# A change to a kernel

A Trainium2 kernel in raw Bass. Each change is traced through the code before it is run; then its result is given, and at the end why.

## The inputs

From the reference program:

~~~python
D_MODEL = 1024
BATCH = 1
SEQ = 1024
DEPTH = 2
PE_DIM = 256
HEAD_DIM = 64
ROPE_THETA = 10000.0
ATT_WIDTH = 3 * D_MODEL // 8
ATT_HEADS = ATT_WIDTH // HEAD_DIM
Q_RANK = D_MODEL // 4
IDX_HEADS = 8
IDX_DIM = 64
TOPK_MAX = 256
Q_BLOCK = 128
RWKV_WIDTH = 3 * D_MODEL // 8
RWKV_HEADS = RWKV_WIDTH // HEAD_DIM
DECAY_RANK = 64
ICLR_RANK = 64
GATE_RANK = 128
GN_EPS = 64e-5
POOL_WINDOWS = (2, 4, 8, 16)
POOL_WIDTH = D_MODEL - ATT_WIDTH - RWKV_WIDTH
POOL_GROUP = POOL_WIDTH // len(POOL_WINDOWS)
A_SIZES = (Q_RANK, HEAD_DIM, HEAD_DIM, IDX_DIM, IDX_HEADS)
B_SIZES = (RWKV_WIDTH, RWKV_WIDTH, RWKV_WIDTH, DECAY_RANK, ICLR_RANK, GATE_RANK)
A_COLS = sum(A_SIZES)
B_COLS = sum(B_SIZES)
N_IN = A_COLS + B_COLS + POOL_WIDTH
MIX_WIDTH = ATT_WIDTH + RWKV_WIDTH + POOL_WIDTH
D_FF = 4 * D_MODEL
ALPHA = (2 * DEPTH) ** 0.25
BETA = (8 * DEPTH) ** -0.25
LN_EPS = 1e-5
RMS_EPS = 1e-6
kernel_name = 'hymba_dsa_rwkv7_pool_deepnorm'
~~~

The reference program's inputs, by name, type and shape:

~~~text
x: float32 [1, 1024, 1024]
p: float32 [2, 1, 1024, 256]
positions: int32 [1, 1024]
ln_emb_g: float32 [1024]
ln_emb_b: float32 [1024]
w_in: float32 [2, 1024, 2120]
w_uq: float32 [2, 256, 384]
w_uqi: float32 [2, 256, 512]
attn_norm_g: float32 [2, 384]
rwkv_mu: float32 [2, 1408]
rwkv_w0: float32 [2, 384]
rwkv_w2: float32 [2, 64, 384]
rwkv_a0: float32 [2, 384]
rwkv_a2: float32 [2, 64, 384]
rwkv_g2: float32 [2, 128, 384]
rwkv_k_k: float32 [2, 384]
rwkv_k_a: float32 [2, 384]
rwkv_r_k: float32 [2, 6, 64]
rwkv_lnx_g: float32 [2, 384]
rwkv_lnx_b: float32 [2, 384]
pool_w: float32 [2, 4, 64, 64]
pool_scale: float32 [2, 256]
w_out: float32 [2, 1024, 1024]
ln1_g: float32 [2, 1024]
ln1_b: float32 [2, 1024]
mlp_w1: float32 [2, 1024, 4096]
mlp_w2: float32 [2, 4096, 1024]
pe_proj: float32 [2, 256, 1024]
pe_gate: float32 [2, 1024, 1024]
pe_gate_b: float32 [2, 1024]
ln2_g: float32 [2, 1024]
ln2_b: float32 [2, 1024]
~~~

## The kernel

This version passes the check below. Parts that the changes do not touch are left out, as marked.

~~~python
from contextlib import ExitStack
import numpy as np
import concourse.bass as bass
from concourse import mybir
F32 = mybir.dt.float32
F32R = mybir.dt.float32r
I32 = mybir.dt.int32
ALU = mybir.AluOpType
ACT = mybir.ActivationFunctionType
ds = bass.ds
P = 128
DM = 1024
S = 1024
DEPTH = 2
KT = DM // P
HALF = 512
NB = S // P
HD = 64
NH = 6
NP = NH // 2
IH = 8
# ... lines 22 to 33 left out
DECAY = float(np.exp(-0.5))
# ... lines 35 to 41 left out
ZW = 18
CQ0, CQ1, KIK, KIKSW, VAIW, PZ0, PZ1, WA, GL = range(9)
R0, K0, V0 = 9, 12, 15
BR, BK, BV, BW, BG = 0, 3, 6, 9, 10
B_OF = {WA: BW, GL: BG, **{R0 + i: BR + i for i in range(3)}, **{K0 + i: BK + i for i in range(3)},
# ... lines 47 to 66 left out
W_LAYER = ZW + N_WOUT + N_GATE + N_MLP
MLP0 = ZW + N_WOUT + N_GATE
GAP_SLOTS = [(MLP0 - 1 - i) % RING for i in range(GAP)]
assert W_LAYER % RING == 0 and MLP0 % RING == 0 and N_F % RING == 0 and 2 * FT == KT
ATTENTION = [("s", 0), ("s", 1), ("lg", 2), ("lg", 3), ("pt", 0), ("pt", 1), ("pv", 0), ("s", 2), ("pv", 1), ("s", 3),
             ("lg", 4), ("lg", 5), ("pt", 2), ("pt", 3), ("pv", 2), ("s", 4), ("pv", 3), ("s", 5), ("lg", 6), ("lg", 7),
             ("pt", 4), ("pt", 5), ("pv", 4), ("pv", 5), ("fin", 0)]
ROUNDS = TOPK // 8
HEAD_START = 4
TOP_ORDER = [3, 4, 5, 6, 7, 2]
ATT_AT = {b: i for i, b in enumerate([0, 1] + TOP_ORDER)}
SLOT = {b: i % 2 for b, i in ATT_AT.items()}
Z_HALVES = {3: 4, 4: 4, 5: 5, 6: 5, 7: 6, 2: 2}
def attention_items(b, lg=None):
    items = [("lg", lg, 0), ("lg", lg, 1)] if lg else []
    return items + [(what, lg if what == "lg" else b, h) for what, h in ATTENTION if what != "lg" or lg]
def columns(item):
    kind, b, _ = item
    keys = (b + 1) * P
    return {"z": KT * HALF, "lg": keys, "s": keys, "pt": keys // 4, "pv": keys, "iq": 16 * P, "q": 12 * P}.get(kind, 0)
def spread_in(items, extra):
    out, k, done, whole = [], 0, 0, sum(columns(item) for item in items)
    for item in items:
        while k < len(extra) and (2 * k + 1) * whole <= 2 * done * len(extra):
            out.append(extra[k])
            k += 1
# ... lines 93 to 98 stand in the diff
    z = early + [item for item in z if item not in early]
    first, second, last = TOP_ORDER[0], TOP_ORDER[1], TOP_ORDER[-1]
    plan = z[:4] + [("iq", first, 0), z[4], ("q", 0, 0)] + z[5:7]
# ... lines 102 to 108 stand in the diff
    for b in TOP_ORDER:
        items = attention_items(before[b], after.get(b))
        n = Z_HALVES[b]
        items = [z[at]] + spread_in(items, z[at + 1:at + n - 1]) + [z[at + n - 1]]
        at += n
        if after.get(b) in after:
# ... lines 115 to 125 stand in the diff
        self.full, self.free = full, free
        self.n = len(uses)
        self.at = {u: i for i, u in enumerate(uses)}
        loud = [u for u in uses if u not in silent]
        self.n_full = len(loud)
        self.at_full = {u: i for i, u in enumerate(loud)}
        assert len(self.at) == self.n
    def before(self, turn, use):
        return turn * self.n + (self.at[use] + 1)
    def written(self, turn, use):
        return turn * self.n_full + (self.at_full[use] + 1)
    def read(self, turn, use):
        return turn * self.n + (self.at[use] + 2)
def trunk(nc, xT, pT, pos, w_in, w_uq, w_lr, w_pool, w_out, w_gate, w_pe, w_1, w_2, par, emb, con1, con2, out):
    cs_dram = nc.dram_tensor("cs_scratch", (2, P, S), F32, kind="Internal").ap()
    with ExitStack() as ctx:
        def sb(name, shape, scope=ctx, dt=F32):
            return scope.enter_context(nc.sbuf_tensor(name, shape, dt))
        def sem(name):
            return ctx.enter_context(nc.semaphore(name))
# ... lines 146 to 151 left out
        def par_col(name, i):
            return PAR[:, PCOL[name] + i:PCOL[name] + i + 1]
        ident, block_ones, mean_ones, causal = cc("ident"), cc("block"), cc("mean"), cc("causal")
# ... lines 155 to 167 left out
        BZ = sb("BZ", [P, 11, S])
# ... lines 169 to 173 left out
        VT = sb("VT", [P, NB, 72], m)
        IW = sb("IW", [P, NB, IH], m)
        UQ = sb("UQ", [P, 14, 2, P], m)
        SC = sb("SC", [P, 2, S], m)
        WK = sb("WK", [P, 2, S], m)
        R = sb("R", [P, 2, S], m)
# ... lines 180 to 187 left out
        SM = sb("SM", [P, NB, NH], m)
# ... lines 189 to 255 left out
        BK_ = [banks[0][:, :], banks[1][:, :], banks[2][:, :], banks[3][:, :], wide1[:, 0:HALF], wide1[:, HALF:],
               wide2[:, 0:HALF], wide2[:, HALF:]]
        WIDE = [wide1, wide2]
        NARROW = [BK_[2], BK_[3]]
        w_landed = [sem(f"w_landed{i}") for i in range(RING)]
        w_used = sem("w_used")
        tables_landed, uqi_landed, uq_landed = sem("tables_landed"), sem("uqi_landed"), sem("uq_landed")
        par_landed, dup_landed, rwkv_landed, pe_landed = (
            sem(n) for n in ("par_landed", "dup_landed", "rwkv_landed", "pe_landed"))
        x_landed = [sem(f"x_landed{i}") for i in range(2)]
        pos_landed, con_landed, cs_stored, out_stored = (
            sem(n) for n in ("pos_landed", "con_landed", "cs_stored", "out_stored"))
        met = sem("met")
        passed = sem("passed")
# ... lines 270 to 272 left out
        cos_ready, cs_ready = sem("cos_ready"), sem("cs_ready")
        ln_sq_later = sem("ln_sq_later")
        ln_mu, ln_xc, ln_sq, ln_sqf, ln_var, ln_std, ln_xn, ln_out = (
            sem(n) for n in ("ln_mu", "ln_xc", "ln_sq", "ln_sqf", "ln_var", "ln_std", "ln_xn", "ln_out"))
        plan = mix_plan()
        wide_uses, narrow_uses = ([], []), []
        for kind, b, h in plan:
            if kind in ("lg", "s", "pt"):
                wide_uses[h % 2].append((kind, b, h))
            elif kind == "rms":
                for c in range(3):
                    wide_uses[c % 2].append(("o", c))
            elif kind in ("vt", "iq", "q") or (kind == "pv" and h == 0):
                narrow_uses.append((kind, b))
# ... lines 287 to 296 stand in the diff
        prep_seq = [("n", 0), ("a", 0), ("e", 0), ("a", 1), ("e", 1), ("a", 2), ("e", 2)] + \
                   [("w", i) for i in range(3)] + [("p", i) for i in range(2)]
        for n, u in enumerate(prep_seq):
            for hf in range(2):
                prep_uses[2 * (n % 2) + hf].append(u)
        prep = [Bank(sem(f"prep_full{i}"), sem(f"prep_free{i}"), prep_uses[i]) for i in range(4)]
        prep_no = {u: n % 2 for n, u in enumerate(prep_seq)}
        tanh_done, key_sq, key_norm = (sem(n) for n in ("tanh_done", "key_sq", "key_norm"))
# ... lines 305 to 315 left out
        rb = [Bank(sem(f"rw_full{i}"), sem(f"rw_free{i}"), loop_uses[i]) for i in range(8)]
        px_ones, exps_ready, v_staged, r_copied, tilde_ready, masked, decay_used, seeds_ready = (
            sem(n) for n in ("px_ones", "exps_ready", "v_staged", "r_copied", "tilde_ready", "masked", "decay_used",
# ... lines 319 to 335 left out
        post_full, post_vector, post_scalar = (sem(n) for n in ("post_full", "post_vector", "post_scalar"))
        y_rstd = sem("y_rstd")
        y_sq, y_scaled, y_affine, bonus_in, bonus_half = (
            sem(n) for n in ("y_sq", "y_scaled", "y_affine", "bonus_in", "bonus_half"))
        def post_bank(use, hf):
            return BK_[2 * (post_seq.index(use) % 4) + hf]
        def post_written(e, L, use, hf):
            e.wait_ge(post_full, L * (2 * len(post_seq)) + (2 * post_seq.index(use) + hf + 1))
        def post_read(e, L, use, hf):
            order, count = (by_vector, post_vector) if use in by_vector else (by_scalar, post_scalar)
            e.wait_ge(count, L * (2 * len(order)) + (2 * order.index(use) + hf + 1))
        N_DENSE = FT + KT
        D_USES = (N_WOUT + KT + FB * N_DENSE) // 2
        d_full = [sem(f"d_full{i}") for i in range(4)]
        d_free = [sem(f"d_free{i}") for i in range(4)]
        pe_full = [sem(f"pe_full{i}") for i in range(4)]
        pe_free = [sem(f"pe_free{i}") for i in range(4)]
        gate_ready, relu_h, square_ready, high_ready, low_ready, w_high = (
            sem(n) for n in ("gate_ready", "relu_h", "square_ready", "high_ready", "low_ready", "w_high"))
        w_low, high_x, low_x = sem("w_low"), sem("high_x"), sem("low_x")
        m_high, m_low = sem("m_high"), sem("m_low")
# ... lines 357 to 372 left out
        def settle(e):
            e.sem_inc(passed, 1)
# ... lines 375 to 381 left out
        def _(e):
            e.dma_start(C1[:, :], con1).then_inc(con_landed, 16)
            e.dma_start(EMB[:, :], emb).then_inc(con_landed, 16)
            e.dma_start(BZ[:, 0, :].bitcast(I32), pos.broadcast_to([P, S])).then_inc(pos_landed, 16)
# ... lines 386 to 396 left out
            with e.Fori(0, DEPTH) as L:
# ... lines 398 to 406 left out
                for hf in range(2):
                    e.wait_ge(kik_done, L * 2 + (hf + 1))
# ... lines 409 to 425 left out
                for i in range(ZW + RING, MLP0 - GAP):
                    weight_block(L, i)
                    if i == ZW + N_WOUT + 1:
                        e.wait_ge(d_full[3], L * D_USES + N_WOUT // 2)
                        settle(e)
# ... lines 431 to 442 left out
        def _(e):
# ... lines 444 to 453 left out
                        e.matmul(BK_[6 + hf], mean_ones, SQ[:, 2 * hf + kt % 2, :], start=kt == 0, stop=kt == KT - 1)\
                         .then_inc(ln_sqf, 1)
            e.sem_inc(w_used, RING)
            for b in zbank + wide + [narrow] + prep + rb:
# ... lines 458 to 464 stand in the diff
            def ring_wait(L, i):
                e.wait_ge(w_landed[i % RING], L * landed_per_layer(i % RING) + landed_before(i))
            def z_half(L, i, hf):
# ... lines 468 to 471 left out
                e.wait_ge(zbank[hf].free, zbank[hf].before(L, i))
# ... lines 473 to 476 left out
                mm.then_inc((zbank[0].full, w_used)[hf], 1)
# ... lines 478 to 486 left out
            def logits(L, b, h):
                n, w, lo = (b + 1) * P, h % 2, HD * (h % 2)
                if h == 0:
                    e.wait_ge(narrow.free, narrow.read(L, ("iq", b)))
                e.wait_ge(wide[w].free, wide[w].before(L, ("lg", b, h)))
                for c in range(0, n, HALF):
                    c1 = min(n, c + HALF)
                    mm = e.matmul(WIDE[w][:, c:c1], IQ[lo:lo + HD, h // 2, :], IK2[lo:lo + HD, c:c1],
                                  start=True, stop=True)
                mm.then_inc(wide[w].full, 1)
            def attention(L, what, b, h):
                n, w, lo = (b + 1) * P, h % 2, HD * (h % 2)
                if what == "s":
                    if h == 0:
                        e.wait_ge(narrow.free, narrow.read(L, ("q", b)))
                    e.wait_ge(wide[w].free, wide[w].before(L, (what, b, h)))
# ... lines 503 to 506 left out
                    mm.then_inc(wide[w].full, 1)
                elif what == "pt":
                    e.wait_ge(wide[w].free, wide[w].before(L, (what, b, h)))
                    e.wait_ge(probs_ready, L * (NB * NH) + (ATT_AT[b] * NH + h + 1))
                    for kt in range(b + 1):
                        mm = e.transpose(WIDE[w][:, kt * P:(kt + 1) * P], PB[:, w, kt * P:(kt + 1) * P], ident)
                    mm.then_inc(wide[w].full, 1)
                else:
                    if h == 0:
                        e.wait_ge(narrow.free, narrow.before(L, ("pv", b)))
                    e.wait_ge(wide[w].free, wide[w].read(L, ("pt", b, h)))
# ... lines 518 to 523 left out
            def was_read(T, bank, use):
                e.wait_ge(rb[bank].free, rb[bank].read(T, use))
# ... lines 526 to 712 left out
            with e.Fori(0, DEPTH) as L:
                for kind, b, h in plan:
                    if kind == "z":
                        z_half(L, b, h)
                    elif kind == "iq":
# ... lines 718 to 720 left out
                        if b in (TOP_ORDER[0], NB // 2):
                            hf = b // (NB // 2)
                            e.wait_ge(zbank[hf].free, zbank[hf].read(L, CQ1))
# ... lines 724 to 728 left out
                    elif kind == "vt":
                        e.wait_ge(zbank[b].free, zbank[b].read(L, VAIW))
# ... lines 731 to 739 left out
                    elif kind == "rms":
                        e.wait_ge(rms_done, L + 1)
                        for c in range(3):
                            w = c % 2
                            e.wait_ge(wide[w].free, wide[w].before(L, ("o", c)))
                            for t in range(NB):
                                mm = e.transpose(WIDE[w][:, t * P:(t + 1) * P], OT[:, t, 2 * c:2 * c + 2, :], ident)
                            mm.then_inc(wide[w].full, 1)
# ... lines 748 to 839 left out
        def _(e):
            def layer_norm(u, gain=None, offset=None, dst=None, high=None, between=None):
# ... lines 842 to 851 left out
                for n in range(2 * KT):
                    hf, kt = n // KT, n % KT
                    if high is not None:
                        e.wait_ge(ln_out, u * 16 + (n + 1))
                        e.activation(high[:, kt, hs(hf)], Y[:, kt, hs(hf)], ACT.Copy).then_inc(high_x, 1)
                    else:
                        e.wait_ge(ln_xn, u * 16 + (n + 1))
                        e.activation(dst[:, kt, hs(hf)], Y[:, kt, hs(hf)], ACT.Identity, bias=offset(kt),
                                     scale=gain(kt)).then_inc(ln_out, 1)
            def tables():
# ... lines 862 to 865 left out
                for j in range(2):
                    e.wait_ge(cos_ready, j + 1)
                    e.dma_start(cs_dram[j], BZ[:, 4 + j, :]).then_inc(cs_stored, 16)
# ... lines 869 to 871 left out
            def attention(L, what, b, h):
                n, w, seq = (b + 1) * P, h % 2, ATT_AT[b] * NH + h
                if what == "s":
                    e.wait_ge(max_ready, L * (NB * NH) + (seq + 1))
                    e.activation(PB[:, w, 0:n], PB[:, w, 0:n], ACT.Exp, bias=NM[:, b, h:h + 1],
                                 scale=HD ** -0.5, accum_out=SM[:, b, h:h + 1]).then_inc(probs_ready, 1)
                else:
                    e.wait_ge(wide[w].full, wide[w].written(L, (what, b, h)))
                    if seq >= 2:
                        e.wait_ge(pv_done, L * (NB * NH) + (seq - 1))
                    e.activation(PT[:, w, 0:b + 1, :], WIDE[w][:, 0:n].rearrange("p (k q) -> p k q", q=P),
                                 ACT.Copy).then_inc(wide[w].free, 1)
            def exps(t):
                sl = tile_columns(t)
                for p in range(NP):
                    e.activation(PX[:, p, :, 1:CH + 1], LP[:, p, sl].rearrange("p (c t) -> p c t", c=2), ACT.Exp,
                                 scale=-DECAY).then_inc(exps_ready, 1)
                e.activation(PI[:, :, :], LP[:, :, sl], ACT.Exp, scale=DECAY).then_inc(exps_ready, 1)
            def stage_v(t):
                e.activation(VS[:, :, :], BZ[:, BV:BV + 3, tile_columns(t)], ACT.Copy).then_inc(v_staged, 1)
            def rwkv_tile(T, t, more):
                def copy(bank, use, dst, src):
                    e.wait_ge(rb[bank].full, rb[bank].written(T, use))
                    e.activation(dst, src, ACT.Copy).then_inc(rb[bank].free, 1)
# ... lines 896 to 901 left out
                e.activation(GT[:, :, :], AR[:, :, 1, :], ACT.Copy).then_inc(r_copied, 1)
# ... lines 903 to 925 left out
                sl = tile_columns(t)
                for c in range(2):
                    e.wait_ge(rb[4 + c].full, rb[4 + c].written(T, f"Y{c}"))
                    e.activation(LP[:, :, sl][:, :, chunk(c)],
                                 BK_[4 + c][:, 3 * HD:6 * HD].rearrange("p (a t) -> p a t", a=3), ACT.Copy)\
                     .then_inc(rb[4 + c].free, 1)
            with e.Fori(0, DEPTH) as L:
                for kind, b, h in plan:
                    if kind == "z" and b not in (KIK, KIKSW):
                        if b in (CQ0, CQ1):
                            dst = A3[:, b - CQ0, :]
                        elif b == VAIW:
                            dst = PT[:, 0, :, :].rearrange("p k q -> p (k q)")
                        elif b in (PZ0, PZ1):
                            dst = PZ[:, b - PZ0, :]
                        else:
                            dst = BZ[:, B_OF[b], :]
                        if h == 0:
                            e.wait_ge(zbank[0].full, zbank[0].written(L, b))
                        else:
                            e.wait_ge(w_used, L * W_LAYER + (RING + b + 1))
                        e.activation(dst[:, hs(h)], BK_[h], ACT.Copy).then_inc(zbank[h].free, 1)
# ... lines 948 to 955 stand in the diff
                        e.wait_ge(par_landed, L * 16 + 16)
                        e.wait_ge(sumsq_ready, L + 1)
                        e.activation(SD[:, :], SS[:, :], ACT.Sqrt, bias=RMS_EPS, scale=1.0 / (NH * HD))\
                         .then_inc(rms_std, 1)
                        for c in range(3):
                            w = c % 2
                            e.wait_ge(wide[w].full, wide[w].written(L, ("o", c)))
                            e.activation(A3[:, c, :], WIDE[w][:, :], ACT.Copy, scale=par_col("ag", c))\
                             .then_inc(wide[w].free, 1)
                meet(e, L, 0)
                for i in range(NP):
                    for hf in range(2):
                        e.activation(T1[:, i, hs(hf)], BZ[:, BK + i, hs(hf)], ACT.Square, scale=par_col("kk", i))\
                         .then_inc(key_sq, 1)
                e.activation(BZ[0:HD, BW, :], BZ[0:HD, BW, :], ACT.Tanh).then_inc(tanh_done, 1)
                for what, i in prep_seq:
# ... lines 972 to 974 left out
                    for hf in range(2):
# ... lines 976 to 978 left out
                        if what == "w":
                            ins = e.activation(LP[:, i, hs(hf)], ps, ACT.Sigmoid, bias=par_col("w0", i))
                        elif what == "a":
                            ins = e.activation(KA[:, i, hs(hf)], ps, ACT.Sigmoid, bias=par_col("a0", i))
                        elif what == "n":
# ... lines 984 to 1006 left out
                for i in range(NP):
                    e.wait_ge(y_scaled, L * 3 + (i + 1))
                    e.activation(LP[:, i, :], LP[:, i, :], ACT.Identity, bias=par_col("lb", i),
                                 scale=par_col("lg", i)).then_inc(y_affine, 1)
                meet(e, L, 2)
                def split_high(L, i, f=0):
# ... lines 1013 to 1023 left out
                    e.activation(WH[:, split_seq(i) % 2, :, :], WR[:, i % RING, :, :], ACT.Copy).then_inc(w_high, 1)
                split_high(L, ZW)
                for kt in range(KT):
                    e.activation(MH[:, kt, :], mixed[kt], ACT.Copy).then_inc(m_high, 1)
# ... lines 1028 to 1032 left out
                for mt in range(KT):
                    if 0 < mt < KT - 1:
                        split_high(L, ZW + N_WOUT + mt + 1)
                    for hf in range(2):
                        b = 2 * (mt % 2) + hf
                        e.wait_ge(d_full[b], L * D_USES + ((N_WOUT + mt) // 2 + 1))
                        e.activation(RB[:, b, :], BK_[b], ACT.Sigmoid, bias=par_col("gb", mt)).then_inc(gate_ready, 1)
                with e.Fori(0, FB) as f:
                    split_high(L, MLP0, f)
                    for j in range(FT):
# ... lines 1043 to 1048 left out
                        for hf in range(2):
                            b = 2 * (n % 2) + hf
                            e.wait_ge(square_ready, L * (2 * FT * FB) + f * (2 * FT) + (2 * j + hf + 1))
                            e.activation(HH[:, j, hs(hf)], RB[:, b, :], ACT.Copy).then_inc(high_ready, 1)
                    for j in range(FT + 1, N_F):
                        split_high(L, MLP0 + j, f)
                layer_norm(L * 2 + 2, lambda kt: par_col("l2g", kt), lambda kt: par_col("l2b", kt), X)
                meet(e, L, 3)
        @block.gpsimd
        def _(e):
            def layer_norm(u):
                for kt in range(KT):
                    e.wait_ge(ln_xc, u * 16 + (KT + kt + 1))
                    if kt >= 2:
                        e.wait_ge(ln_sqf, u * 16 + (KT + kt - 1))
                    if not isinstance(u, int):
                        settle(e)
                    y = Y[:, kt, hs(1)]
# ... lines 1067 to 1090 stand in the diff
                    else:
                        e.memset(dst[:, 0:POOL_HALO], 0.0)
                        e.tensor_copy(dst[:, POOL_HALO:POOL_HALO + 1], z[:, 0:1])
                        e.tensor_tensor(dst[:, POOL_HALO + 1:n], z[:, 1:HALF], z[:, 0:HALF - 1], ALU.add)
                    e.drain()
                    valid = 1
                    for step in (2,) if j == 0 else (2, 4, 8):
                        src, dst, valid = dst, src, valid + step
                        e.tensor_tensor(dst[:, valid:n], src[:, valid:n], src[:, valid - step:n - step], ALU.add)
                        e.drain()
                    first = 0
                    for lo, win in ((0, src), (HD, dst)):
                        q = slice(lo, lo + HD)
                        if hf == 0:
                            first = 16
                            e.tensor_tensor(win[q, POOL_HALO:POOL_HALO + first], win[q, POOL_HALO:POOL_HALO + first],
                                            C1[q, CC["invc"] + 16 * j:CC["invc"] + 16 * (j + 1)], ALU.mult)
                        e.tensor_scalar(win[q, POOL_HALO + first:n], win[q, POOL_HALO + first:n],
                                        C1[q, CC["invw"] + j:CC["invw"] + j + 1], None, ALU.mult)
                        e.drain()
                        e.tensor_tensor(z[q, hs(hf)], win[q, POOL_HALO:n], z[q, hs(hf)], ALU.subtract)
                        e.drain()
            def tilde(T, t):
                sl = tile_columns(t)
# ... lines 1115 to 1117 left out
                for k, src, px in ((0, KK[:, :, sl], slice(0, CH)), (1, BZ[:, BR:BR + 3, sl], slice(1, CH + 1))):
# ... lines 1119 to 1121 left out
                e.tensor_tensor(BT[:, :, :], KA[:, :, sl], PI[:, :, :], ALU.mult).then_inc(tilde_ready, 1)
                e.tensor_tensor(KTL[:, :, :], BZ[:, BK:BK + 3, sl], PI[:, :, :], ALU.mult).then_inc(tilde_ready, 1)
# ... lines 1124 to 1129 left out
            def rwkv_tile(T, t, more):
                am = AM[:, :, 0, :]
                for lo, hi, banks in ((0, 4, ((0, "hE"), (1, "hO"))), (4, 6, ((2, "aE"), (3, "aO")))):
                    for bank, use in banks:
                        e.wait_ge(rb[bank].free, rb[bank].read(T, use))
                    settle(e)
# ... lines 1136 to 1140 left out
                    e.tensor_tensor(TT[:, hh, :], TT[:, hh, :], spread(i64, hi - lo), ALU.add)\
# ... lines 1142 to 1144 left out
                if more:
                    e.wait_ge(rb[5].full, rb[5].written(T, "tA"))
                    e.wait_ge(r_copied, T + 1)
                    settle(e)
                    tilde(T + 1, t + 1)
            with e.Fori(0, DEPTH) as L:
                e.wait_ge(par_landed, L * 16 + 16)
# ... lines 1152 to 1158 stand in the diff
                        e.tensor_tensor(WK[:, w, 0:n], WK[:, w, 0:n], SC[:, w, 0:n], ALU.subtract)
# ... lines 1160 to 1173 stand in the diff
                tilde(L * NB, 0)
                with e.Fori(0, NB - 1) as t:
                    rwkv_tile(L * NB + t, t, True)
                rwkv_tile(L * NB + (NB - 1), NB - 1, False)
                for i in range(NP):
                    e.wait_ge(bonus_half, L * 3 + (i + 1))
                    settle(e)
                    e.tensor_tensor(G3[:, i, :], G3[:, i, :], BZ[:, BK + i, :], ALU.mult).then_inc(bonus_in, 1)
                meet(e, L, 2)
                def split_low(i, f=0):
                    s = split_seq(i) % 2
                    e.wait_ge(w_high, L * N_SPLIT + f * N_F + (split_seq(i) + 1))
                    e.tensor_tensor(WL[:, s, :, :], WR[:, i % RING, :, :], WH[:, s, :, :].bitcast(F32), ALU.subtract)
                    e.drain().then_inc(w_low, 1)
                    e.drain().then_inc(w_used, 1 + GAP * (i == MLP0 - GAP - 1))
                for i in range(ZW, MLP0 - GAP):
                    split_low(i)
                    if i == ZW + N_WOUT + 1:
# ... lines 1192 to 1198 left out
        def _(e):
            def layer_norm(u, between=None, affine=None, high_before=0):
                for hf in range(2):
                    e.wait_ge(ln_mu, u * 2 + (hf + 1))
                    for kt in range(KT):
                        e.tensor_tensor(Y[:, kt, hs(hf)], Y[:, kt, hs(hf)], BK_[4 + hf], ALU.subtract)\
# ... lines 1205 to 1235 left out
            def reduced_angle(j, quarter):
                e.tensor_scalar(BZ[:, 2, :], BZ[:, 1, :], 1 / TWO_PI, quarter, ALU.mult, ALU.add)
                e.drain()
                e.tensor_scalar(BZ[:, 2, :], BZ[:, 2, :], MAGIC, None, ALU.add)
                e.drain()
                e.tensor_scalar(BZ[:, 2, :], BZ[:, 2, :], MAGIC, None, ALU.subtract)
                e.drain()
                e.scalar_tensor_tensor(BZ[:, 3, :], BZ[:, 2, :], -C1F, BZ[:, 1, :], ALU.mult, ALU.add)
                e.drain()
                e.scalar_tensor_tensor(BZ[:, 3, :], BZ[:, 2, :], -C2F, BZ[:, 3, :], ALU.mult, ALU.add)
                e.drain()
                e.scalar_tensor_tensor(BZ[:, j, :], BZ[:, 2, :], -C3F, BZ[:, 3, :], ALU.mult, ALU.add)
                e.drain()
                if quarter:
                    e.tensor_scalar(BZ[:, j, :], BZ[:, j, :], float(np.pi / 2), None, ALU.add)
                    e.drain()
                e.tensor_scalar(BZ[:, j, :], BZ[:, j, :], PI_SAFE, -PI_SAFE, ALU.min, ALU.max)
# ... lines 1253 to 1261 left out
            def rotate(L, use, dst, n):
                b = use[1]
                q = slice(b * P, (b + 1) * P)
                ps = [NARROW[i][:, 0:n * P].rearrange("p (a t) -> p a t", a=n) for i in range(2)]
                e.wait_ge(narrow.full, narrow.written(L, use))
                e.tensor_tensor(dst[:, :, :], ps[0], spread(CT[:, q], n), ALU.mult)
# ... lines 1268 to 1292 stand in the diff
                if i < ROUNDS - 1:
                    e.drain()
                else:
                    e.drain().then_inc(topk_done, 1)
            def maximum(L, b, h):
                n, w = (b + 1) * P, h % 2
                bias = WK[:, SLOT[b], 0:n] if b else causal
                if h == 0 and b != TOP_ORDER[-1]:
                    e.wait_ge(bias_ready, L * N_BIAS + (ATT_AT[b] + 1))
                e.wait_ge(wide[w].full, wide[w].written(L, ("s", b, h)))
                settle(e)
                e.tensor_tensor_reduce(out=PB[:, w, 0:n], in0=WIDE[w][:, 0:n], in1=bias, scale=1.0,
                                       scalar=-3e38, op0=ALU.add, op1=ALU.max, accum_out=MX[:, b, h:h + 1])\
                 .then_inc(wide[w].free, 1)
# ... lines 1307 to 1309 left out
            def finish_attention(L, b):
                e.wait_ge(pv_done, L * (NB * NH) + NH * (ATT_AT[b] + 1))
# ... lines 1312 to 1317 left out
                e.tensor_tensor_reduce(out=T2[:, 0:3, :].rearrange("p a t -> p (a t)"), in0=o, in1=o, scale=1.0,
                                       scalar=0.0, op0=ALU.mult, op1=ALU.add, accum_out=SS[:, b:b + 1])
# ... lines 1320 to 1329 left out
            def mask_seeds(T, g):
# ... lines 1331 to 1335 left out
                e.tensor_tensor(TI[:, g::2, :], TI[:, g::2, :], spread(i64, 3), ALU.add).then_inc(rb[2 + g].free, 1)
            def rwkv_tile(T, more):
# ... lines 1338 to 1341 left out
                for i in lv:
                    for g in range(2):
                        full(T, g, ("XE", "XO")[g] + str(i))
                        e.tensor_tensor(XS[:, g::2, :], heads3(g, 0), spread(i64, 3), ALU.add).then_inc(rb[g].free, 1)
# ... lines 1346 to 1363 left out
            with e.Fori(0, DEPTH) as L:
                e.wait_ge(tables_landed, L * 32 + 32)
                for kind, b, h in plan:
                    if kind == "z" and b in (KIK, KIKSW):
                        if h == 0:
                            e.wait_ge(zbank[0].full, zbank[0].written(L, b))
                        else:
                            e.wait_ge(w_used, L * W_LAYER + (RING + b + 1))
                        e.tensor_tensor(PB[:, b - KIK, hs(h)], BK_[h], (CT, ST)[b - KIK][:, hs(h)], ALU.mult)\
                         .then_inc(zbank[h].free, 1)
                        if b == KIKSW:
                            q = hs(h)
                            e.drain()
                            e.tensor_tensor(A3[0:HD, 2, q], PB[0:HD, 0, q], PB[0:HD, 1, q], ALU.add)
                            e.tensor_tensor(IK2[HD:P, q], PB[HD:P, 0, q], PB[HD:P, 1, q], ALU.add)
                            e.drain().then_inc(kik_done, 1)
                    elif kind == "iq":
                        rotate(L, (kind, b), IQ, 4)
                    elif kind == "q":
                        rotate(L, (kind, b), QT, 3)
                    elif kind == "vt":
                        e.wait_ge(narrow.full, narrow.written(L, (kind, b)))
                        k = slice(4 * b, 4 * (b + 1))
# ... lines 1387 to 1396 stand in the diff
                        work, n = WK[:, SLOT[b], 0:(b + 1) * P], (b + 1) * P
                        e.tensor_tensor(work, work, SC[:, SLOT[b], 0:n], ALU.subtract)
                        e.drain()
                        e.tensor_scalar(work, work, 0.0, BIG, ALU.is_equal, ALU.mult)
                        e.drain()
                    elif kind == "s":
                        maximum(L, b, h)
                    elif kind == "fin":
                        finish_attention(L, b)
                    elif kind == "rms":
# ... lines 1407 to 1421 left out
                for hf in range(2):
                    e.wait_ge(prep[2 * n + hf].free, prep[2 * n + hf].read(L, ("n", 0)))
# ... lines 1424 to 1426 left out
                for i in range(NP):
# ... lines 1428 to 1433 left out
                    for hf in range(2):
                        e.wait_ge(prep[2 * n + hf].free, prep[2 * n + hf].read(L, ("a", i)))
# ... lines 1436 to 1440 left out
                for i in range(NP):
                    n = prep_no[("w", i)]
                    for hf in range(2):
                        e.wait_ge(prep[2 * n + hf].free, prep[2 * n + hf].read(L, ("w", i)))
# ... lines 1445 to 1453 left out
                def centre(i):
                    for hf in range(2):
                        post_written(e, L, ("mean", i), hf)
                        e.scalar_tensor_tensor(LP[:, i, hs(hf)], post_bank(("mean", i), hf), -1.0 / HD,
                                               LP[:, i, hs(hf)], ALU.mult, ALU.add).then_inc(post_vector, 1)
# ... lines 1459 to 1503 left out
                for mt in range(KT):
                    for hf in range(2):
# ... lines 1506 to 1510 left out
                        e.scalar_tensor_tensor(Y[:, mt, hs(hf)], Y[:, mt, hs(hf)], ALPHA, RST[:, hf, :],
                                               ALU.mult, ALU.add).then_inc(d_free[b], 1)
                with e.Fori(0, FB) as f:
                    for j in range(FT):
# ... lines 1515 to 1519 left out
                        for hf in range(2):
                            b = 2 * (n % 2) + hf
                            e.wait_ge(high_ready, L * (2 * FT * FB) + f * (2 * FT) + (2 * j + hf + 1))
                            e.tensor_tensor(HL[:, j, hs(hf)], RB[:, b, :], HH[:, j, hs(hf)].bitcast(F32),
                                            ALU.subtract).then_inc(low_ready, 1)
                            e.drain().then_inc(d_free[b], 1)
                    for i in range(KT):
                        n = N_WOUT + KT + FT + i
                        for hf in range(2):
                            b = 2 * (n % 2) + hf
                            e.wait_ge(d_full[b], L * D_USES + f * (N_DENSE // 2) + (n // 2 + 1))
                            e.tensor_tensor(Y[:, i, hs(hf)], Y[:, i, hs(hf)], BK_[b], ALU.add).then_inc(d_free[b], 1)
# ... lines 1532 to 1548 left out
    before, upto = same & (i[:, None] < i[None]), same & (i[:, None] <= i[None])
# ... lines 1550 to 1558 left out
def kernel(**inputs):
# ... lines 1560 to 1564 left out
    def blocks(w, kt, cols):
        L, _, M = w.shape
# ... lines 1567 to 1584 left out
    mu = a["rwkv_mu"]
    mu = _np.concatenate([mu[:, 0:1152], mu[:, 1152:1280], mu[:, 1280:1408]], 1)
# ... lines 1587 to 1620 left out
~~~

## The check

Each version is built for the chip and then run in the instruction-level simulator with its race detector on. The run must end, and the outputs must be finite and agree with the reference within bounds. A version can fail by a data race, a semaphore race, a deadlock, NaN or inf, wrong values, a read of memory that it has not written, or a refusal by the build. The simulator fills memory that was never written with NaN and refuses most reads of bytes that still belong to an earlier tile.

## Change 1, to the kernel above

~~~diff
--- before.py
+++ after.py
@@ -93,6 +93,9 @@
         out.append(item)
         done += columns(item)
     return out + extra[k:]
+SHIFT_PARTS = 6
+def shift_parts(tiles):
+    return [("shift", i, part) for i in tiles for part in (range(2) if i in (PZ0, PZ1) else range(SHIFT_PARTS))]
 def mix_plan():
     z = [("z", i, hf) for i in range(ZW) for hf in range(2)]
     early = [("z", i, 0) for i in range(4)] + [("z", 0, 1), ("z", 1, 1), ("z", 4, 0)]
@@ -102,7 +105,7 @@
     at = 10
     plan += [z[7], ("vt", 0, 0)] + spread_in(attention_items(0, first), z[8:at])
     plan += [("vt", 1, 0), ("iq", second, 0), ("q", 1, 0)]
-    shifted = 5
+    shifted, waiting = 5, []
     def whole_blocks():
         return [i for i in range(ZW) if ("z", i, 1) in z[:at]]
     before, after = dict(zip(TOP_ORDER, [1] + TOP_ORDER)), dict(zip(TOP_ORDER, TOP_ORDER[1:]))
@@ -115,11 +118,12 @@
             items.append(("iq", after[after[b]], 0))
         items.append(("q", b, 0))
         rounds = [("round", b, i) for i in range(ROUNDS)]
-        plan += items[:1] + rounds[:HEAD_START] + spread_in(items[1:], rounds[HEAD_START:])
+        items = items[:1] + rounds[:HEAD_START] + spread_in(items[1:], rounds[HEAD_START:])
+        plan += spread_in(items, shift_parts(waiting))
         plan.append(("bias", b, 0))
-        plan += [("shift", i, 0) for i in range(shifted, len(whole_blocks()))]
+        waiting = range(shifted, len(whole_blocks()))
         shifted = len(whole_blocks())
-    plan += z[at:] + attention_items(last) + [("shift", i, 0) for i in range(shifted, ZW)] + [("rms", 0, 0)]
+    plan += z[at:] + attention_items(last) + shift_parts([*waiting, *range(shifted, ZW)]) + [("rms", 0, 0)]
     return plan
 class Bank:
     def __init__(self, full, free, uses, silent=()):
@@ -287,10 +291,11 @@
         zbank = [Bank(sem(f"z_full{i}"), sem(f"z_free{i}"), list(range(ZW))) for i in range(2)]
         wide = [Bank(sem(f"wide_full{i}"), sem(f"wide_free{i}"), wide_uses[i]) for i in range(2)]
         narrow = Bank(sem("narrow_full"), sem("narrow_free"), narrow_uses, [("pv", b) for b in range(NB)])
-        kik_done, relu_used, topk_done, bias_ready = (
-            sem(n) for n in ("kik_done", "relu_used", "topk_done", "bias_ready"))
+        kik_done, relu_used, scores_ready, topk_done, bias_ready = (
+            sem(n) for n in ("kik_done", "relu_used", "scores_ready", "topk_done", "bias_ready"))
         max_ready, probs_ready, pv_done, sumsq_ready, rms_std, rms_done = (
             sem(n) for n in ("max_ready", "probs_ready", "pv_done", "sumsq_ready", "rms_std", "rms_done"))
+        weights_ready, weighted = sem("weights_ready"), sem("weighted")
         NTOP = NB - FIRST_TOPK
         N_BIAS = NB - 1
         prep_uses = [[], [], [], []]
@@ -458,7 +463,6 @@
                 e.sem_inc(b.free, 1)
             for s in d_free + pe_free:
                 e.sem_inc(s, 1)
-            e.sem_inc(relu_used, 2)
             e.wait_ge(con_landed, 32)
             layer_norm(0, x_landed)
             e.drain().then_inc(met, 1)
@@ -948,8 +952,22 @@
                     elif kind == "lg":
                         n, w = (b + 1) * P, h % 2
                         e.wait_ge(wide[w].full, wide[w].written(L, ("lg", b, h)))
-                        e.wait_ge(relu_used, L * (NTOP * IH) + (TOP_ORDER.index(b) * IH + h + 1))
+                        k = TOP_ORDER.index(b) * (IH - 1)
+                        if h > 2:
+                            e.wait_ge(relu_used, L * (NTOP * (IH - 1)) + (k + h - 2))
+                        elif h < 2 and k:
+                            e.wait_ge(relu_used, L * (NTOP * (IH - 1)) + (k - 1 + h))
                         e.activation(R[:, w, 0:n], WIDE[w][:, 0:n], ACT.Relu).then_inc(wide[w].free, 1)
+                        if h == 0:
+                            e.wait_ge(weights_ready, L * 2 + (1 + b // (NB // 2)))
+                            if ATT_AT[b] >= 4:
+                                e.wait_ge(bias_ready, L * N_BIAS + (ATT_AT[b] - 1))
+                            settle(e)
+                        e.drain()
+                        to = R[:, w, 0:n] if h else SC[:, SLOT[b], 0:n]
+                        e.activation(to, R[:, w, 0:n], ACT.Copy, scale=IW[:, b, h:h + 1]).then_inc(weighted, 1)
+                        if h == 0:
+                            e.drain()
                     elif kind in ("s", "pt"):
                         attention(L, kind, b, h)
                     elif kind == "rms":
@@ -1067,24 +1085,31 @@
                     e.tensor_tensor(SQ[:, 2 + kt % 2, :], y, y, ALU.mult).then_inc(ln_sq_later, 1)
             layer_norm(0)
             meet(e, 0, -1)
-            def shift(tile, mu):
+            def shift(tile, mu, part):
                 d = SHT[:, 0, 0:HALF]
-                e.tensor_tensor(d, tile[:, HALF - 1:S - 1], tile[:, HALF:S], ALU.subtract)
-                e.drain()
-                e.tensor_scalar(d, d, mu, None, ALU.mult)
-                e.drain()
-                e.tensor_tensor(tile[:, HALF:S], tile[:, HALF:S], d, ALU.add)
-                e.drain()
-                e.tensor_scalar(d[:, 0:1], tile[:, 0:1], -1.0, None, ALU.mult)
-                e.tensor_tensor(d[:, 1:HALF], tile[:, 0:HALF - 1], tile[:, 1:HALF], ALU.subtract)
-                e.drain()
-                e.tensor_scalar(d, d, mu, None, ALU.mult)
-                e.drain()
-                e.tensor_tensor(tile[:, 0:HALF], tile[:, 0:HALF], d, ALU.add)
-                e.drain()
-            def pool(j):
+                if part == 0:
+                    e.tensor_tensor(d, tile[:, HALF - 1:S - 1], tile[:, HALF:S], ALU.subtract)
+                elif part in (1, 4):
+                    e.tensor_scalar(d, d, mu, None, ALU.mult)
+                elif part == 2:
+                    e.tensor_tensor(tile[:, HALF:S], tile[:, HALF:S], d, ALU.add)
+                elif part == 3:
+                    e.tensor_scalar(d[:, 0:1], tile[:, 0:1], -1.0, None, ALU.mult)
+                    e.tensor_tensor(d[:, 1:HALF], tile[:, 0:HALF - 1], tile[:, 1:HALF], ALU.subtract)
+                else:
+                    e.tensor_tensor(tile[:, 0:HALF], tile[:, 0:HALF], d, ALU.add)
+                e.drain()
+            def scores(L, b, h):
+                n, sl, w = (b + 1) * P, SLOT[b], h % 2
+                e.wait_ge(weighted, L * (NTOP * IH) + (TOP_ORDER.index(b) * IH + h + 1))
+                settle(e)
+                e.tensor_tensor(SC[:, sl, 0:n], SC[:, sl, 0:n], R[:, w, 0:n], ALU.add).then_inc(relu_used, 1)
+                e.drain()
+                if h == IH - 1:
+                    e.tensor_tensor(SC[:, sl, b * P:n], SC[:, sl, b * P:n], causal, ALU.add).then_inc(scores_ready, 1)
+            def pool(j, part):
                 z, n = PZ[:, j, :], POOL_HALO + HALF
-                for hf in (1, 0):
+                for hf in (1 - part,):
                     src, dst = SHT[:, 0, :], SHT[:, 1, :]
                     if hf == 1:
                         e.tensor_tensor(dst[:, 1:n], z[:, S - n + 1:S], z[:, S - n:S - 1], ALU.add)
@@ -1152,7 +1177,7 @@
                 settle(e)
                 e.memset(WK[:, 1, 0:P], 0.0).then_inc(bias_ready, 1)
                 e.tensor_copy(WK[:, 1, P:2 * P], causal).then_inc(bias_ready, 1)
-                for kind, b, _ in plan:
+                for kind, b, part in plan:
                     if kind == "bias" and b != TOP_ORDER[-1]:
                         n, w = (b + 1) * P, SLOT[b]
                         e.wait_ge(topk_done, L * NTOP + (TOP_ORDER.index(b) + 1))
@@ -1160,14 +1185,16 @@
                         e.drain()
                         e.tensor_scalar(WK[:, w, 0:n], WK[:, w, 0:n], 0.0, BIG, ALU.is_equal, ALU.mult)\
                          .then_inc(bias_ready, 1)
-                    elif kind == "shift" and b in B_OF:
-                        for hf in range(2):
-                            e.wait_ge(zbank[hf].free, zbank[hf].read(L, b))
-                        shift(BZ[:, B_OF[b], :], par_col("mu", B_OF[b]))
+                    elif kind == "lg" and part:
+                        scores(L, b, part)
                     elif kind == "shift":
-                        for hf in range(2):
-                            e.wait_ge(zbank[hf].free, zbank[hf].read(L, b))
-                        pool(b - PZ0)
+                        if part == 0:
+                            for hf in range(2):
+                                e.wait_ge(zbank[hf].free, zbank[hf].read(L, b))
+                        if b in B_OF:
+                            shift(BZ[:, B_OF[b], :], par_col("mu", B_OF[b]), part)
+                        else:
+                            pool(b - PZ0, part)
                 meet(e, L, 0)
                 meet(e, L, 1)
                 e.wait_ge(px_ones, L + 1)
@@ -1268,25 +1295,13 @@
                 e.tensor_tensor(T2[:, 0:n, :], ps[1], spread(ST[:, q], n), ALU.mult)
                 e.drain()
                 e.tensor_tensor(dst[:, :, :], dst[:, :, :], T2[:, 0:n, :], ALU.add).then_inc(narrow.free, 1)
-            def scores(L, b, h):
-                n, s, w = (b + 1) * P, SLOT[b], h % 2
-                if h == 0 and ATT_AT[b] >= 4:
-                    e.wait_ge(bias_ready, L * N_BIAS + (ATT_AT[b] - 1))
-                e.wait_ge(wide[w].free, wide[w].read(L, ("lg", b, h)))
-                if h == 0:
-                    e.tensor_scalar(SC[:, s, 0:n], R[:, w, 0:n], IW[:, b, h:h + 1], None, ALU.mult)\
-                     .then_inc(relu_used, 1)
-                else:
-                    e.scalar_tensor_tensor(SC[:, s, 0:n], R[:, w, 0:n], IW[:, b, h:h + 1], SC[:, s, 0:n],
-                                           ALU.mult, ALU.add).then_inc(relu_used, 1)
-                e.drain()
-                if h == IH - 1:
-                    e.tensor_tensor(SC[:, s, b * P:n], SC[:, s, b * P:n], causal, ALU.add)
-                    e.drain()
             def topk_round(L, b, i):
                 n, s = (b + 1) * P, SLOT[b]
                 work = WK[:, s, 0:n]
                 src = work if i else SC[:, s, 0:n]
+                if i == 0:
+                    e.wait_ge(scores_ready, L * NTOP + (TOP_ORDER.index(b) + 1))
+                    settle(e)
                 e.max(M8[:, :], src)
                 e.drain()
                 e.match_replace(work, M8[:, :], src, BIG)
@@ -1387,10 +1402,8 @@
                         e.tensor_copy(VT[:, k, :], NARROW[0].rearrange("p (k c) -> p k c", k=4)[:, :, 0:72])\
                          .then_inc(narrow.free, 1)
                         e.drain()
-                        e.tensor_scalar(IW[:, k, :], VT[:, k, HD:HD + IH], IH ** -0.5 * HD ** -0.5, None, ALU.mult)
-                        e.drain()
-                    elif kind == "lg":
-                        scores(L, b, h)
+                        e.tensor_scalar(IW[:, k, :], VT[:, k, HD:HD + IH], IH ** -0.5 * HD ** -0.5, None, ALU.mult)\
+                         .then_inc(weights_ready, 1)
                     elif kind == "round":
                         topk_round(L, b, h)
                     elif kind == "bias" and b == TOP_ORDER[-1]:
~~~

### Trace

1. Hunks in order.
   - `shift_parts`: 2 parts for PZ0/PZ1, 6 for other tiles.
   - `mix_plan`: shifts are carried in `waiting` and spread through the next block's items; leftovers come at the end.
   - Semaphores: adds `scores_ready`, `weights_ready`, `weighted`; the initial `relu_used` credit of 2 goes.
   - ScalarE `lg`: new `relu_used` counts, then a scaling Copy into `R`, or into `SC` for h=0.
   - GpSimd: `shift` and `pool` split by part; new `scores` adds R into SC.
   - GpSimd plan loop dispatches `lg` and the parts.
   - VectorE: `scores` removed; `topk_round` waits on `scores_ready`; the `vt` scaling of IW increments `weights_ready` and loses its drain.

2. Plan. `waiting, shifted = [], 5` at first; each pass emits the previous `waiting`, then `waiting = range(shifted, len(whole_blocks()))`. The tail emits `[*waiting, *range(shifted, ZW)]`. Each tile 5..17 therefore appears once with all its parts. Does spreading reorder anything else? `spread_in` keeps both lists' order, and `shift` enters neither `wide_uses` nor `narrow_uses`. Each shift still follows its z halves, so bank counts are unchanged.

3. Shift parts. Parts 0,1,2,3,4,5 map to subtract, scale by mu, add to the upper half, the two lower differences, scale, add. This is the old sequence, with `e.drain()` after each part. Pool part 0 gives hf=1 and part 1 gives hf=0, the old `(1, 0)`. Can another instruction spoil `SHT` between parts? On this engine only `scores` and `bias` interleave, and they touch SC, R, WK and `causal`. Parts of one tile stay consecutive among shifts. The zbank wait sits in part 0 and later parts follow it on the same queue. Closed.

4. R reuse. `relu_used` rises 7 per block (h=1..7), with `k = index * 7`.
   - First block, h=0,1: no wait and no previous reader in layer 0. In layer 1 the last readers are GpSimd adds before `meet(e, L, 0)`, so the layer's meets separate them.
   - h=2: R[:,0] was read last by ScalarE's own h=0 Copy, followed by `if h == 0: e.drain()`.
   - h=3 waits for k+1, the add of h=1; h=7 waits for k+5, the add of h=5.
   - Second block, k=7: h=0 waits for 6, the add of h=6 on slot 0; h=1 waits for 7, the add of h=7 on slot 1.
   - Last block, k=35: h=0 waits for 34, h=7 for 40, out of 42 per layer.
   With six blocks in TOP_ORDER the base `NTOP * 7` is 42. Removing the credit agrees with these counts.

5. ScalarE chain. Relu writes R from PSUM and frees the bank; `e.drain()` precedes the Copy that reads R. The Trainium skill says ScalarE takes a scale as a per-partition pointer operand and can write SBUF. Is IW ready? `weights_ready` gets one increment per `vt`, two per layer; b=3 and b=2 wait for L*2+1, b=4..7 for L*2+2, covering IW slices 0..3 and 4..7. The increment is on the producing instruction itself. The second `vt` writes other columns than IW[:,3], so an early read does not meet it. The next layer's writes come after the meets.

6. SC producers. `weighted` rises 8 per block; `scores` h=1 waits for base+2, which includes the h=0 Copy into SC. Each add drains before the next, h=7 drains before the causal add, and that add increments `scores_ready` once per block. VectorE's first round waits index+1. Operands are all SBUF, so GpSimd's PSUM ban is respected.

7. SC reuse. Block at ATT_AT=4 shares slot 0 with ATT_AT=2. ScalarE waits `bias_ready` 3. The two initial increments plus the block at ATT_AT=2 make 3; that bias waited `topk_done` and drained its SC read. ATT_AT=7 waits for 6, the bias of ATT_AT=5. ATT_AT 2 and 3 meet only the previous layer. Thus neither VectorE's round-0 read nor GpSimd's subtraction is overrun.

8. What did the removed VectorE `scores` also order?
   - Its wait on `wide` free told VectorE that all `lg` matmuls were done before `rotate` rewrote IQ. Does `rotate` now overwrite IQ while logits still read it? `items.append(("iq", after[after[b]], 0))` stands after the `lg` items of `after[b]`, and `iq second` follows `attention_items(0, first)`. TensorE issues the iq matmuls after those logits, and the Trainium skill says matmuls complete in program order. `narrow.full` for iq therefore implies the logits finished reading IQ.
   - WK: round 0 of block i writes the slot of block i-2. That block's `maximum` calls occur in iteration i-1, before i's rounds on the same queue, and had waited `bias_ready`. The `scores_ready` chain also passes through that count from ATT_AT=4.
   - Drains: rounds and `vt` carry their own before dependent reads; IW is no longer read by VectorE. M8 and WK stay drained inside `topk_round`. `finish_attention`'s middle lines are left out.

9. Deadlock? Take plan order as a serial schedule. Each new wait refers to an earlier plan item, or, for `weighted`, to ScalarE's Copy of the same `lg` item: `lg` of block i (in iteration i-1) needs bias i-2, appended at the end of iteration i-2; that bias needs rounds already placed; rounds need `lg` items of the previous iteration; R credits come from `lg` two heads earlier. `vt 0` precedes block 3's `lg`, `vt 1` block 4's. GpSimd's shift parts wait only for earlier z reads. Could GpSimd reach bias before scores? It walks the same plan, so no. No cycle appears.

10. Values and space. Relu, multiply by IW, sum over eight heads, add causal: the old formula, with products stored before adding. No buffer is added, only three semaphores. Initial memory is always written first: SC by h=0, R by Relu.

11. Forecast. No fault found. The riskiest access is ScalarE's h=0 Copy into `SC[:, SLOT[b]]`, now on a third engine; `e.wait_ge(bias_ready, L * N_BIAS + (ATT_AT[b] - 1))` closes it. Next is the IQ rewrite, closed by TensorE order behind `narrow.full`. The change should pass; the remainder is for left-out lines.

Verdict before the run: it passes the check (chance of passing: 87 in 100).

### Result

The version passed the check. It also gave the right result on a Trainium2 chip.

## Why change 1 passed

A near version failed with a data race:

~~~text
RaceCondition: Single-core race (core 0)
WRITE(R) without proper synchronization with prior op READ(R) which is Pool instruction #22, but this WRITE is only synchronized with Pool instructions through #21.
Prior Instruction I-7563 :  PL TensorTensor out=[dt.float32@SC_set:[[2048, 128], [1, 512]]] in=[dt.float32@SC_set:[[2048, 128], [1, 512]], dt.float32@R_set+1024:[[2048, 128], [1, 512]]] op=AluOpType.add  update:S[relu_used]++1
Current Instruction I-5886 : ACT Activation wait:S[relu_used]>=R[Activation_tmp_5883] out=[dt.float32@R_set+1024:[[2048, 128], [1, 640]]] in=[dt.float32@wide2_set:[[1024, 128], [1, 640]], 0, 1, 0] func=ActivationFunctionType.Relu  update:S[wide_free1]++1
~~~

From that version to this one:

~~~diff
--- before.py
+++ after.py
@@ -464,5 +464,4 @@
             for s in d_free + pe_free:
                 e.sem_inc(s, 1)
-            e.sem_inc(relu_used, 2)
             e.wait_ge(con_landed, 32)
             layer_norm(0, x_landed)
@@ -954,5 +953,9 @@
                         n, w = (b + 1) * P, h % 2
                         e.wait_ge(wide[w].full, wide[w].written(L, ("lg", b, h)))
-                        e.wait_ge(relu_used, L * (NTOP * IH) + (TOP_ORDER.index(b) * IH + h + 1))
+                        k = TOP_ORDER.index(b) * (IH - 1)
+                        if h > 2:
+                            e.wait_ge(relu_used, L * (NTOP * (IH - 1)) + (k + h - 2))
+                        elif h < 2 and k:
+                            e.wait_ge(relu_used, L * (NTOP * (IH - 1)) + (k - 1 + h))
                         e.activation(R[:, w, 0:n], WIDE[w][:, 0:n], ACT.Relu).then_inc(wide[w].free, 1)
                         if h == 0:
@@ -965,5 +968,5 @@
                         e.activation(to, R[:, w, 0:n], ACT.Copy, scale=IW[:, b, h:h + 1]).then_inc(weighted, 1)
                         if h == 0:
-                            e.drain().then_inc(relu_used, 1)
+                            e.drain()
                     elif kind in ("s", "pt"):
                         attention(L, kind, b, h)
~~~

The easiest place to break was `R`'s reuse across blocks. Relu h=1 of b=4 overwrites `R[:, 1]`, last read by GpSimd's add for h=7 of b=3.

Here only `scores` increments `relu_used`, seven per block in queue order. With k = 7, h=1 waits for `k - 1 + h` = 7, which only that h=7 add, the seventh in queue order, completes. Head 2 needs no count: slot 0's last reader is ScalarE's own Copy of h=0, and `if h == 0: e.drain()` follows it.

The near version mixed two producers: `e.drain().then_inc(relu_used, 1)` on ScalarE plus the GpSimd adds, over a credit of 2. Relu h=1 of b=4 waited for 8+1+1 = 10, so eight real increments. ScalarE's two drains (b=3 and b=4) and six adds (h=1 to 6) meet that without the h=7 add.

The message fits: a 640-wide write at `R_set+1024` against a 512-wide read by Pool #22, synchronized only through #21. The widths give b=4 and b=3; the heads, likely h=1 and h=7, follow from the recount.

The deciding rule comes from the code, and the message confirms it: a count filled by two engines proves an add done only if the wait cannot be met without it.

The trace in hindsight. The forecast was right. Step 4 decided it: its count of 7 for h=1 of the second block is the one the near version got wrong (for h=0 that version's wait still needed the add of h=6), and 6, 34, 40 and 42 recount correctly. Step 4's first block of layer 1 rests on `meet`, whose body is left out, and step 8 admits the left-out middle of `finish_attention`. Step 11 ranked the `SC` Copy above the `R` reuse, though the near failure lay in `R`. The pass settles the doubts over the left-out lines as far as the checker goes; the chip result was also right.

To carry over. When a buffer's reuse wait counts increments and one reader moves to another engine, count per producer which increments can fill the wait, above all at the first heads of a new block; a total that one engine can reach early does not prove the other's last read.
